# Reordering the weight prefetch queue between the mixer and the first expert blocks, with one scratch buffer moved and two arrival semaphores merged

A Trainium2 kernel in raw Bass, reviewed for correctness before it was run.

## The reference

~~~python
import math
import jax, jax.numpy as jnp
from jax import lax
import numpy as np
D_MODEL = 1024
BATCH = 1
SEQ = 256
DEPTH = 1
CHUNK = 64
Q_BLOCK = 128
SSM_WIDTH = D_MODEL // 2
SSM_GROUP = 16
SSM_GROUPS = SSM_WIDTH // SSM_GROUP
SSM_STATE = 64
ATT_HEADS = 4
ATT_SUB_DIM = 64
ATT_V_DIM = 2 * ATT_SUB_DIM
ATT_QK_WIDTH = ATT_HEADS * 2 * ATT_SUB_DIM
ATT_V_WIDTH = ATT_HEADS * ATT_V_DIM
IN_WIDTH = SSM_WIDTH + 2 * ATT_QK_WIDTH + ATT_V_WIDTH + 2 * D_MODEL
N_EXPERTS = 32
TOP_K = 4
D_EXPERT = D_MODEL
SWIGLU_ALPHA = 1.702
SWIGLU_LIMIT = 7.0
MOE_BLOCK = 256
RMS_EPS = 1e-6
kernel_name = "hybrid_s5_diffattn_moe_block"
def rms_norm(x, g):
    xf = x.astype(jnp.float32)
    y = xf * lax.rsqrt(jnp.mean(xf * xf, axis=-1, keepdims=True) + RMS_EPS)
    return (y * g.astype(jnp.float32)).astype(x.dtype)
def _complex_linear_combine(left, right):
    a1r, a1i, b1r, b1i = left
    a2r, a2i, b2r, b2i = right
    ar = a2r * a1r - a2i * a1i
    ai = a2r * a1i + a2i * a1r
    br = a2r * b1r - a2i * b1i + b2r
    bi = a2r * b1i + a2i * b1r + b2i
    return (ar, ai, br, bi)
def s5_branch(u, a_re, a_im, log_dt, b_re, b_im, c_re, c_im, d_skip, w_glu, b_glu):
    f32 = jnp.float32
    bsz, seq, _ = u.shape
    ug = u.astype(f32).reshape(bsz, seq, SSM_GROUPS, SSM_GROUP)
    dt = jnp.exp(log_dt.astype(f32))[:, None]
    lr = a_re.astype(f32)
    li = a_im.astype(f32)
    mag = jnp.exp(lr * dt)
    abar_r = mag * jnp.cos(li * dt)
    abar_i = mag * jnp.sin(li * dt)
    den = lr * lr + li * li
    nr = abar_r - 1.0
    ni = abar_i
    coef_r = (nr * lr + ni * li) / den
    coef_i = (ni * lr - nr * li) / den
    br_ = b_re.astype(f32)
    bi_ = b_im.astype(f32)
    bbar_r = coef_r[..., None] * br_ - coef_i[..., None] * bi_
    bbar_i = coef_r[..., None] * bi_ + coef_i[..., None] * br_
    inp_r = jnp.einsum('blgh,gph->blgp', ug, bbar_r)
    inp_i = jnp.einsum('blgh,gph->blgp', ug, bbar_i)
    a_r = jnp.broadcast_to(abar_r, inp_r.shape)
    a_i = jnp.broadcast_to(abar_i, inp_i.shape)
    _, _, st_r, st_i = lax.associative_scan(
        _complex_linear_combine, (a_r, a_i, inp_r, inp_i), axis=1)
    y = (jnp.einsum('blgp,ghp->blgh', st_r, c_re.astype(f32))
         - jnp.einsum('blgp,ghp->blgh', st_i, c_im.astype(f32))
         + d_skip.astype(f32).reshape(SSM_GROUPS, SSM_GROUP) * ug)
    y = jax.nn.gelu(y.reshape(bsz, seq, SSM_WIDTH))
    y = y * jax.nn.sigmoid(y @ w_glu.astype(f32) + b_glu.astype(f32))
    return y.astype(u.dtype)
def diff_attention(q, k, v, q_g, k_g, lq1, lk1, lq2, lk2, subln_g, lambda_init):
    f32 = jnp.float32
    bsz, seq, _ = q.shape
    q = rms_norm(q.reshape(bsz, seq, ATT_HEADS, 2, ATT_SUB_DIM), q_g)
    k = rms_norm(k.reshape(bsz, seq, ATT_HEADS, 2, ATT_SUB_DIM), k_g)
    v = v.reshape(bsz, seq, ATT_HEADS, ATT_V_DIM)
    lam = (jnp.exp(jnp.sum(lq1.astype(f32) * lk1.astype(f32)))
           - jnp.exp(jnp.sum(lq2.astype(f32) * lk2.astype(f32))) + lambda_init)
    n_blocks = seq // Q_BLOCK
    q_blocks = q.reshape(bsz, n_blocks, Q_BLOCK, ATT_HEADS, 2, ATT_SUB_DIM).transpose(1, 0, 2, 3, 4, 5)
    key_chunk = jnp.arange(seq) // CHUNK
    scale = ATT_SUB_DIM ** -0.5
    def one_block(args):
        qblk, bi = args
        qpos = bi * Q_BLOCK + jnp.arange(Q_BLOCK)
        allowed = key_chunk[None, :] <= (qpos // CHUNK)[:, None]
        s = jnp.einsum('bqhtd,bkhtd->bhtqk', qblk, k).astype(f32) * scale
        p = jax.nn.softmax(jnp.where(allowed, s, -jnp.inf), axis=-1)
        w = p[:, :, 0] - lam * p[:, :, 1]
        return jnp.einsum('bhqk,bkhe->bqhe', w.astype(v.dtype), v)
    o = lax.map(one_block, (q_blocks, jnp.arange(n_blocks)))
    o = o.transpose(1, 0, 2, 3, 4).reshape(bsz, seq, ATT_HEADS, ATT_V_DIM)
    o = rms_norm(o, subln_g) * (1.0 - lambda_init)
    return o.reshape(bsz, seq, ATT_V_WIDTH)
def moe_ffn(hn, w_router, b_router, w_up, b_up, w_down, b_down):
    bsz, seq, dm = hn.shape
    xf = hn.reshape(-1, dm)
    n_tok = xf.shape[0]
    logits = (xf @ w_router + b_router).astype(jnp.float32)
    top_v, top_i = lax.top_k(logits, TOP_K)
    top_w = jax.nn.softmax(top_v, axis=-1)
    m = n_tok * TOP_K
    flat_e = top_i.reshape(-1)
    flat_tok = jnp.repeat(jnp.arange(n_tok, dtype=jnp.int32), TOP_K)
    flat_w = top_w.reshape(-1)
    order = jnp.argsort(flat_e)
    sorted_e = flat_e[order]
    counts = jnp.bincount(flat_e, length=N_EXPERTS)
    padded = ((counts + MOE_BLOCK - 1) // MOE_BLOCK) * MOE_BLOCK
    pad_end = jnp.cumsum(padded)
    pad_start = pad_end - padded
    start = jnp.cumsum(counts) - counts
    dest = pad_start[sorted_e] + jnp.arange(m) - start[sorted_e]
    n_rows = ((m + MOE_BLOCK - 1) // MOE_BLOCK) * MOE_BLOCK + N_EXPERTS * MOE_BLOCK
    n_blocks = n_rows // MOE_BLOCK
    row_tok = jnp.zeros((n_rows,), jnp.int32).at[dest].set(flat_tok[order])
    row_w = jnp.zeros((n_rows,), jnp.float32).at[dest].set(flat_w[order])
    block_e = jnp.minimum(
        jnp.searchsorted(pad_end, jnp.arange(n_blocks) * MOE_BLOCK, side='right'), N_EXPERTS - 1)
    xs = xf[row_tok].reshape(n_blocks, MOE_BLOCK, dm)
    def expert_block(args):
        xb, e = args
        hup = xb @ w_up[e] + b_up[e]
        glu = jnp.minimum(hup[:, 0::2], SWIGLU_LIMIT)
        lin = jnp.clip(hup[:, 1::2], -SWIGLU_LIMIT, SWIGLU_LIMIT)
        act = glu * jax.nn.sigmoid(SWIGLU_ALPHA * glu) * (lin + 1.0)
        return act @ w_down[e] + b_down[e]
    ys = lax.map(expert_block, (xs, block_e)).reshape(n_rows, dm)
    out = jnp.zeros_like(xf).at[row_tok].add(ys * row_w[:, None].astype(ys.dtype))
    return out.reshape(bsz, seq, dm)
def setup_inputs(seed: int = 0) -> dict:
    key = jax.random.key(seed)
    ks = jax.random.split(key, 32)
    f32 = jnp.float32
    def nrm(k, shape, scale):
        return jax.random.normal(k, shape, f32) * scale
    G, P, H, S = SSM_GROUPS, SSM_STATE, SSM_GROUP, SSM_WIDTH
    a_im_init = jnp.pi * jnp.arange(P, dtype=f32)
    return {
        "x": nrm(ks[0], (BATCH, SEQ, D_MODEL), 1.0),
        "norm1_g": 1.0 + nrm(ks[1], (DEPTH, D_MODEL), 0.02),
        "w_in": nrm(ks[2], (DEPTH, D_MODEL, IN_WIDTH), D_MODEL ** -0.5),
        "b_gate": nrm(ks[3], (DEPTH, 2 * D_MODEL), 0.01),
        "ssm_a_re": -0.5 + nrm(ks[4], (DEPTH, G, P), 0.01),
        "ssm_a_im": a_im_init + nrm(ks[5], (DEPTH, G, P), 0.01),
        "ssm_log_dt": jax.random.uniform(ks[6], (DEPTH, G), f32, math.log(1e-3), math.log(1e-1)),
        "ssm_b_re": nrm(ks[7], (DEPTH, G, P, H), (2 * H) ** -0.5),
        "ssm_b_im": nrm(ks[8], (DEPTH, G, P, H), (2 * H) ** -0.5),
        "ssm_c_re": nrm(ks[9], (DEPTH, G, H, P), (2 * P) ** -0.5),
        "ssm_c_im": nrm(ks[10], (DEPTH, G, H, P), (2 * P) ** -0.5),
        "ssm_d": nrm(ks[11], (DEPTH, S), 1.0),
        "ssm_w_glu": nrm(ks[12], (DEPTH, S, S), S ** -0.5),
        "ssm_b_glu": nrm(ks[13], (DEPTH, S), 0.01),
        "q_norm_g": 1.0 + nrm(ks[14], (DEPTH, ATT_SUB_DIM), 0.02),
        "k_norm_g": 1.0 + nrm(ks[15], (DEPTH, ATT_SUB_DIM), 0.02),
        "lambda_q1": nrm(ks[16], (DEPTH, ATT_SUB_DIM), 0.1),
        "lambda_k1": nrm(ks[17], (DEPTH, ATT_SUB_DIM), 0.1),
        "lambda_q2": nrm(ks[18], (DEPTH, ATT_SUB_DIM), 0.1),
        "lambda_k2": nrm(ks[19], (DEPTH, ATT_SUB_DIM), 0.1),
        "subln_g": 1.0 + nrm(ks[20], (DEPTH, ATT_V_DIM), 0.02),
        "w_proj_ssm": nrm(ks[21], (DEPTH, S, D_MODEL), S ** -0.5),
        "w_proj_att": nrm(ks[22], (DEPTH, ATT_V_WIDTH, D_MODEL), ATT_V_WIDTH ** -0.5),
        "w_out": nrm(ks[23], (DEPTH, D_MODEL, D_MODEL), D_MODEL ** -0.5),
        "norm2_g": 1.0 + nrm(ks[24], (DEPTH, D_MODEL), 0.02),
        "w_router": nrm(ks[25], (DEPTH, D_MODEL, N_EXPERTS), D_MODEL ** -0.5),
        "b_router": nrm(ks[26], (DEPTH, N_EXPERTS), 0.01),
        "w_up": nrm(ks[27], (DEPTH, N_EXPERTS, D_MODEL, 2 * D_EXPERT), D_MODEL ** -0.5),
        "b_up": nrm(ks[28], (DEPTH, N_EXPERTS, 2 * D_EXPERT), 0.01),
        "w_down": nrm(ks[29], (DEPTH, N_EXPERTS, D_EXPERT, D_MODEL), D_EXPERT ** -0.5),
        "b_down": nrm(ks[30], (DEPTH, N_EXPERTS, D_MODEL), 0.01),
    }
def reference(x, norm1_g, w_in, b_gate, ssm_a_re, ssm_a_im, ssm_log_dt, ssm_b_re, ssm_b_im,
              ssm_c_re, ssm_c_im, ssm_d, ssm_w_glu, ssm_b_glu, q_norm_g, k_norm_g,
              lambda_q1, lambda_k1, lambda_q2, lambda_k2, subln_g, w_proj_ssm, w_proj_att,
              w_out, norm2_g, w_router, b_router, w_up, b_up, w_down, b_down):
    split_at = [SSM_WIDTH,
                SSM_WIDTH + ATT_QK_WIDTH,
                SSM_WIDTH + 2 * ATT_QK_WIDTH,
                SSM_WIDTH + 2 * ATT_QK_WIDTH + ATT_V_WIDTH,
                SSM_WIDTH + 2 * ATT_QK_WIDTH + ATT_V_WIDTH + D_MODEL]
    h = x
    for l in range(DEPTH):
        lambda_init = 0.8 - 0.6 * math.exp(-0.3 * l)
        xn = rms_norm(h, norm1_g[l])
        z = xn @ w_in[l]
        u, q, k, v, g_ssm, g_att = jnp.split(z, split_at, axis=-1)
        y_ssm = s5_branch(u, ssm_a_re[l], ssm_a_im[l], ssm_log_dt[l], ssm_b_re[l], ssm_b_im[l],
                          ssm_c_re[l], ssm_c_im[l], ssm_d[l], ssm_w_glu[l], ssm_b_glu[l])
        y_att = diff_attention(q, k, v, q_norm_g[l], k_norm_g[l], lambda_q1[l], lambda_k1[l],
                               lambda_q2[l], lambda_k2[l], subln_g[l], lambda_init)
        gate_ssm = jax.nn.sigmoid(g_ssm + b_gate[l, :D_MODEL])
        gate_att = jax.nn.sigmoid(g_att + b_gate[l, D_MODEL:])
        mixed = gate_ssm * (y_ssm @ w_proj_ssm[l]) + gate_att * (y_att @ w_proj_att[l])
        h = h + mixed @ w_out[l]
        hn = rms_norm(h, norm2_g[l])
        h = h + moe_ffn(hn, w_router[l], b_router[l], w_up[l], b_up[l], w_down[l], b_down[l])
    return h
_drawn_inputs = setup_inputs
def setup_inputs(seed=0):
    import zlib
    import numpy as np
    out = dict(_drawn_inputs(seed))
    spreads = {}
    factors = {'b_gate': 8.0,
     'ssm_a_re': 64.0,
     'ssm_c_re': 3.117,
     'ssm_b_glu': 23.535,
     'k_norm_g': 3.022,
     'b_up': 8.0,
     'b_down': 8.0,
     'ssm_b_re': 2.988,
     'ssm_b_im': 3.91,
     'ssm_c_im': 8.0}
    for name, (base, spread) in spreads.items():
        noise = np.random.default_rng([zlib.crc32(name.encode()), seed]).standard_normal(out[name].shape)
        drawn = base * np.exp(spread * noise) if base else spread * noise
        out[name] = __import__('jax').numpy.asarray(drawn.astype(out[name].dtype))
    for name, factor in factors.items():
        out[name] = (out[name] * factor).astype(out[name].dtype)
    return out
~~~

## The kernel before

This version passed the check below.

Parts that the change does not touch are left out, as marked.

~~~python
import math
from contextlib import ExitStack
import concourse.bass as bass
from concourse import mybir
ALU = mybir.AluOpType
ACT = mybir.ActivationFunctionType
F32 = mybir.dt.float32
I32 = mybir.dt.int32
U32 = mybir.dt.uint32
AX = mybir.AxisListType.X
P = 128
D = 1024
TOK = 256
TT = TOK // P
KT = D // P
G, PS, H = 32, 64, 16
GG = G // 2
S = G * H
L = P // H
NC = TOK // L
HEADS, SUB = 4, 64
AW = HEADS * 2 * SUB
WIN = S + 3 * AW + 2 * D
CHUNK = 64
E, TOPK = 32, 4
SLOTS = 64
EXTRA = TOK * TOPK // (SLOTS + 1)
TURN = E // 2
ALPHA, LIMIT, EPS = 1.702, 7.0, 1e-6
LAMBDA_INIT = 0.8 - 0.6 * math.exp(0.0)
BIG = 1e30
ROUND = 1.5 * 2.0 ** 23
TWO_PI_1 = 6.28125
TWO_PI_2 = 0.0019350051879882812
TWO_PI_3 = 2 * math.pi - TWO_PI_1 - TWO_PI_2
PIECE = 256
PIECES = 25
LC = 3 * E
RING = 3
SEMS = """diag scale_ps ident a_in c_in b_in vec_in d_in lam_in dve_step pool_step x_sq x_var x_rs xn xT_ps xT dt aT_in
 aT_ps cT_ps trig sincos win_t cp_ready u_sb dram_out u_back q_sq v_sb qk_var qk_rs qk_tm wT_ps wT_sb
 kk_ps kk_sb kk_d m_zero m_in cp_zero U_ps U_sb st_ps st_sb sT_ps s_prev y_ps y_sb yT_ps gelu_sq
 gelu_w gelu_s yT glu_ps glu_s yg gate_sb qkT_ps qkT kz_fill score smax prob lam_e lam_n wt w_ps
 w_sb oT_ps o_sq o_ms o_var o_rs oT ps_ssm ps_att mixed h h_sq h_var h_rs wr_g hT_ps hT lg_ps top_e
 top_x gw rk_ps gT_ps gT bd_in bsel table_in table sel xr_ps xrow xg_ps xg swt_ps swT glu_sb
 sig act aT2_ps aT2 ysb summed up_used dn_used bup_used dsel fin fin_out wr_in loop_z u_turn
 ahead_in up_tail dn_tail wg gated first_rows row_left row_right cT g1_in gate_ps out_ps rank routed o_read row_used up_half warm row_in""".split()
def mixer_and_experts(nc, a, out):
    ctx = ExitStack()
    with ctx:
        KB = 256
        arena = ctx.enter_context(nc.sbuf_tensor("arena", [P, 207 * KB], F32))
        u_dram = nc.dram_tensor("u_scratch", (TOK, S), F32, kind="Internal").ap()
        table_dram = nc.dram_tensor("table_scratch", (P, 3), I32, kind="Internal").ap()
        def at(kb, *dims):
            n = 1
            for d in dims:
                n *= d
            o = int(kb * KB)
            v = arena[:, o:o + n]
            names = "abcd"[:len(dims)]
            if len(dims) > 1:
                v = v.rearrange(f"p ({' '.join(names)}) -> p {' '.join(names)}",
                                **{k: d for k, d in zip(names, dims)})
            return v
        UT, DT = KT // 2, KT // 4
        SHARED = UT - 2
        ORDER = (SHARED, *range(SHARED), SHARED + 1)
        ORDER_0 = (0, 2, 1, 3)
        ORDER_LAST = (*range(SHARED, UT), *range(SHARED))
        up_w = [[at(16 * j, 2, 2, D) for j in range(UT)] for _ in range(2)]
        up_w[1][SHARED:] = [at(kb, 2, 2, D) for kb in (104, 160)]
        dn_w = [[at(kb, 4, D) for kb in (64, 80)], [at(kb, 4, D) for kb in (176, 120)]]
        CW = 9 * H
        CR = at(0, GG, 2, CW)
        CI = at(18, GG, 2, CW)
        WR = at(36, GG, P)
        WI = at(44, GG, P)
        KK = at(36, 4, 2, P)
        WIN_M = at(52, GG, 2, P)
        MM = at(68, G, P)
        tA = at(68, GG, 9, H)
        tB = at(172, GG, 9, H)
        U = at(84, 8, 4, NC)
        uc = at(88, L, P)
        uc2 = at(92, 8, L, H)
        Y_sb = at(88, L, 4, 2, H)
        wg = at(68, 4, 4, P)
        u_tm = at(92, TT, S)
        S_sb = at(92, 4, 2, P)
        hx = at(96, TT, D)
        Rr, Ri = at(104, GG, NC), at(106, GG, NC)
        magz = at(108, GG, NC)
        bbr, bbi = at(110, GG, H), at(111, GG, H)
        oT = at(104, HEADS, TOK)
        o2 = at(108, HEADS, TOK)
        xnT = at(112, KT, TOK)
        xT = at(84, KT, TOK)
        diag = at(194, TT, P)
        x_scale = at(195, TOK)
        stream = [at(120 + 8 * i, 8, PIECE) for i in range(RING)]
        last_piece = at(112, 8, PIECE)
        gates = at(144, 16, TOK)
        x_junk = at(144, TT, D)
        c_sb = at(152, 2, 4, 2, PS)
        br_raw, bi_raw = at(156, GG, H), at(157, GG, H)
        q_tm, k_tm = at(160, TT, AW), at(164, TT, AW)
        yg = at(160, 4, TOK)
        ge1, ge2 = at(160, L, 4, NC), at(164, L, 4, NC)
        o_rs = at(164, HEADS, TOK)
        v_tm = at(168, TT, AW)
        qz = at(172, 2, HEADS, TOK)
        kz = at(180, 2, HEADS, TOK)
        mixT = at(144, KT, TOK)
        mtmp = at(108, 2, 2 * TOK)
        prob = at(188, 2, 2 * TOK)
        wmix = at(192, 2, TOK)
        wTs = at(194, 2, 2, P)
        cTr, cTi = at(188, GG, H), at(189, GG, H)
        Pr, Pi = at(190, GG, 9), at(190.75, GG, 9)
        Vr, Vi = at(191.5, GG, L), at(192, GG, L)
        scratch = [at(184 + i, GG, H) for i in range(4)]
        scratch_2 = [at(192 + i, GG, H) for i in range(4)]
        It = at(52, 4, GG, NC)
        Spr, Spi = at(196, GG, NC), at(198, GG, NC)
        dB, dd = at(196, 4, 2, H), at(197, 4, 2, H)
        yT = at(196, 4, TOK)
        ident = at(200, P)
        ones = at(200.5, P)
        ltri = at(201, P)
        iota = at(201.5, 5 * SLOTS)
        tq = at(202.75, TOK)
        tk = at(203.75, TOK)
        e_rows = at(204.75, E)
        hsel = at(205, H)
        small = at(205.0625, 496)
        def sm(o, *dims):
            n = 1
            for d in dims:
                n *= d
            v = small[:, o:o + n]
            names = "abc"[:len(dims)]
            if len(dims) > 1:
                v = v.rearrange(f"p ({' '.join(names)}) -> p {' '.join(names)}",
                                **{k: d for k, d in zip(names, dims)})
# ... lines 146 to 165 left out
        rinv = sm(284, 2, 2)
        warm = sm(288, 1)
        hv = sm(454, TT)
        hrs = sm(456, TT)
# ... lines 170 to 204 left out
        gw = at(203.5, TT, 2, E)
        rank = at(149, TT, E)
        cnt = at(204, E)
        ovf = at(204.125, E)
# ... lines 209 to 219 left out
        B = [ctx.enter_context(nc.psum_tensor(f"bank{i}", [P, 512], F32)) for i in range(8)]
        s = {n: ctx.enter_context(nc.semaphore(n)) for n in SEMS}
        x_in = [ctx.enter_context(nc.semaphore(f"x{t}_in")) for t in range(TT)]
        last_in = ctx.enter_context(nc.semaphore("last_piece_in"))
        slot_in = [ctx.enter_context(nc.semaphore(f"slot{i}_in")) for i in range(RING)]
        up_in = [[ctx.enter_context(nc.semaphore(f"up{i}_in")) for i in range(UT)]] * 2
        up_in[1] = up_in[0][:SHARED] + [ctx.enter_context(nc.semaphore(f"up{i}_in_odd")) for i in range(SHARED, UT)]
        dn_in = [[ctx.enter_context(nc.semaphore(f"dn{i}_in_{parity}")) for i in range(DT)]
                 for parity in ("even", "odd")]
        piece_used = ctx.enter_context(nc.semaphore("piece_used"))
        bup_in = ctx.enter_context(nc.semaphore("bup_in"))
        def slot_of(i):
            return last_piece if i == PIECES - 1 else stream[i % RING]
        def halves(i):
            return slot_of(i).rearrange("p a b -> p (a b)").rearrange("p (k n) -> p k n", k=4)
# ... lines 235 to 267 left out
        def _(sp):
            def load_up_tile(b, e, parity, j):
                sp.dma_start(up_w[parity][j],
                             w_up[bass.ds(e, 1), 2 * P * j:2 * P * (j + 1), :]
                             .rearrange("o (p r) (h n) -> p (o r) h n", r=2, h=2)).then_inc(up_in[parity][j], 16)
            def load_dn(b, e, parity, j):
                sp.dma_start(dn_w[parity][j],
                             w_dn[bass.ds(e, 1), 4 * P * j:4 * P * (j + 1), :]
# ... lines 276 to 285 left out
            for i in range(16):
# ... lines 287 to 311 left out
                    skip = a["ssm_d"][0:1, :].rearrange("o (i q n) -> o q i n", i=4, q=4)
                    for q in range(4):
                        sp.dma_start(dB[32 * q:32 * q + 32].rearrange("p i t h -> p i (t h)"),
                                     skip[:, q].to_broadcast([32, 4, 2 * H])).then_inc(s["d_in"], 16)
                if i == 5:
                    sp.dma_start(bgate, a["b_gate"][0].rearrange("(n p) -> p n", p=P),
                                 allow_slow_non_contiguous=True).then_inc(s["vec_in"], 16)
                    sp.dma_start(subg, a["subln_g"][0].rearrange("(p o) -> p o", o=1)).then_inc(s["vec_in"], 16)
                if i == 6:
                    for t in range(4):
                        sp.dma_start(bglu[32 * t:32 * t + 32],
                                     a["ssm_b_glu"][0][P * t:P * t + P].rearrange("(q r) -> r q", q=4),
                                     allow_slow_non_contiguous=True).then_inc(s["vec_in"], 16)
                if i == 7:
                    for t in range(2):
                        for dst, name in ((qg, "q_norm_g"), (kg, "k_norm_g")):
                            sp.dma_start(dst[64 * t:64 * t + 64], a[name][0].rearrange("(p o) -> p o", o=1))\
                              .then_inc(s["vec_in"], 16)
            def load_piece(i):
                sp.wait_ge(piece_used, 16 if i == PIECES - 1 else i - RING + 1)
                for dst, src in piece(i):
                    sp.dma_start(dst, src).then_inc(last_in if i == PIECES - 1 else slot_in[i % RING], 16)
            def load_row(dst, e, r, j=0):
                return sp.dma_start(dst, w_up[e, 2 * P * j:2 * P * (j + 1), :]
                                    .rearrange("(p r) (h n) -> r p h n", r=2, h=2)[r])
            def load_ahead_part(q):
                sp.dma_start(ahead_row[q], w_up[1, 0:2 * P, 512 * q:512 * q + 512]
                             .rearrange("(p r) n -> r p n", r=2)[0]).then_inc(s["ahead_in"], 16)
            sp.wait_ge(s["y_ps"], 2)
            load_up_tile(0, 0, 0, 0)
            load_up_tile(0, 0, 0, 1)
            load_piece(16)
            load_up_tile(0, 0, 0, 2)
            load_piece(17)
            load_up_tile(0, 0, 0, 3)
            load_piece(18)
            sp.wait_ge(s["yT_ps"], 2)
            load_dn(0, 0, 0, 1)
            load_piece(PIECES - 1)
            sp.wait_ge(s["wt"], 8)
            load_dn(1, 1, 1, 0)
            load_piece(19)
            load_dn(0, 0, 0, 0)
            load_piece(20)
            load_piece(21)
            sp.wait_ge(s["oT"], 1)
            load_up_tile(1, 1, 1, SHARED + 1)
            load_piece(22)
            load_piece(23)
            sp.wait_ge(s["mixed"], 4)
            load_row(up_w[1][SHARED][:, 0], 1, 0, SHARED).then_inc(s["row_in"], 16)
            load_ahead_part(3)
            for q in range(4):
                sp.dma_start(bup[E * q:E * q + E], b_up[:, 512 * q:512 * q + 512]).then_inc(bup_in, 16)
            sp.wait_ge(s["out_ps"], 3)
            load_dn(1, 1, 1, 1)
            sp.wait_ge(s["out_ps"], 5)
            load_row(up_w[1][SHARED][:, 1], 1, 1, SHARED).then_inc(up_in[1][SHARED], 16)
            load_ahead_part(2)
            sp.wait_ge(s["lg_ps"], 2)
            for q in range(2):
                load_ahead_part(q)
            def load_up(b, e, parity, order=ORDER):
                for k in range(SHARED):
                    sp.wait_ge(s["up_used"], UT * b - UT + order.index(k) + 1)
                    load_up_tile(b, e, parity, k)
            def load_ahead(b, e, parity):
                sp.wait_ge(s["up_used"], UT * b - UT)
                for k in range(SHARED, UT):
                    load_up_tile(b, e, parity, k)
            def load_downs(b, e, parity):
                for j in range(DT):
                    sp.wait_ge(s["dn_used"], DT * b - 2 * DT + j + 1)
                    load_dn(b, e, parity, j)
            def expert_of(b):
                return sp.value_load(table_row[0:1, bass.ds(3 * b, 1)], min_val=0, max_val=E - 1)
            sp.wait_ge(s["row_used"], 1)
            load_row(up_w[1][0][:, 0], 1, 1).then_inc(s["ahead_in"], 16)
            sp.wait_ge(s["up_used"], 1)
            load_row(up_w[0][0][:, 1], 2, 1).then_inc(up_in[0][0], 16)
            for nth, j in enumerate(ORDER_0[1:]):
                sp.wait_ge(s["up_used"], nth + 2)
                if j < SHARED:
                    load_up_tile(1, 1, 1, j)
                else:
                    load_up_tile(2, 2, 0, j)
            load_downs(2, 2, 0)
            sp.wait_ge(s["up_used"], UT + ORDER.index(0) + 1)
            load_row(up_w[0][0][:, 0], 2, 0).then_inc(up_in[0][0], 16)
            sp.wait_ge(s["up_used"], UT + ORDER.index(1) + 1)
            load_up_tile(2, 2, 0, 1)
            load_ahead(3, 3, 1)
            load_downs(3, 3, 1)
            load_up(3, 3, 1)
            load_ahead(4, 4, 0)
            load_downs(4, 4, 0)
            sp.wait_ge(s["table_in"], 16)
            fourth_last = sp.value_load(table_row[0:1, 2:3], min_val=E - 4, max_val=E + EXTRA - 3)
            last_b = fourth_last + 3
            with sp.Fori(4, TURN, 2) as b:
                this, after, later = expert_of(b), expert_of(b + 1), expert_of(b + 2)
                after_up = expert_of(b + 1)
                load_up(b, this, 0)
                load_ahead(b + 1, after, 1)
                load_downs(b + 1, after, 1)
                load_up(b + 1, after_up, 1)
                load_ahead(b + 2, later, 0)
                load_downs(b + 2, later, 0)
            load_up(TURN, expert_of(TURN), 0)
            load_ahead(TURN + 1, expert_of(TURN + 1), 1)
            with sp.Fori(TURN + 1, last_b, 2) as b:
                this, after, later = expert_of(b), expert_of(b + 1), expert_of(b + 2)
                after_up = expert_of(b + 1)
                load_up(b, this, 1)
                load_downs(b, this, 1)
                load_ahead(b + 1, after, 0)
                load_up(b + 1, after_up, 0)
                load_downs(b + 1, after, 0)
                load_ahead(b + 2, later, 1)
            last = expert_of(last_b)
            sp.wait_ge(s["up_used"], UT * last_b - UT + ORDER_LAST.index(0) + 1)
            load_up_tile(last_b, last, 1, 0)
            sp.wait_ge(s["up_used"], UT * last_b - UT + ORDER_LAST.index(1) + 1)
            for r, arrived in enumerate((s["up_tail"], up_in[1][1])):
                sp.dma_start(up_w[1][1][:, r], w_up[bass.ds(last, 1), 2 * P:4 * P, :]
                             .rearrange("o (p r) (h n) -> r p (o h) n", r=2, h=2)[r]).then_inc(arrived, 16)
            sp.wait_ge(s["dn_used"], DT * last_b - 2 * DT + 1)
            load_dn(last_b, last, 1, 0)
            sp.wait_ge(s["dn_used"], DT * last_b - 2 * DT + 2)
            for half, arrived in enumerate((s["dn_tail"], dn_in[1][1])):
                sp.dma_start(dn_w[1][1][:, 2 * half:2 * half + 2], w_dn[bass.ds(last, 1), 4 * P:8 * P, :]
                             .rearrange("o (p q r) n -> q p (o r) n", q=2, r=2)[half]).then_inc(arrived, 16)
# ... lines 444 to 450 left out
        def _(pool):
            steps = [0]
            def link(ins):
                steps[0] += 1
                ins.then_inc(s["pool_step"], 1)
                pool.wait_ge(s["pool_step"], steps[0])
            pool.memset(warm, 0.0).then_inc(s["warm"], 1)
            pool.wait_ge(s["warm"], 1)
            pool.memset(ones, 1.0)
            link(pool.memset(ident, 0.0))
# ... lines 461 to 533 left out
        def _(pe):
            def piece_arrived(i):
                if i == PIECES - 1:
                    pe.wait_ge(last_in, 16)
                    return
# ... lines 539 to 551 left out
            def z_piece(i, tokens, bank, t):
                piece_arrived(i)
                for k in range(4):
                    last = pe.matmul(B[bank][:, :], tokens[:, 4 * (i % 2) + k, P * t:P * t + P],
                                     halves(i)[:, k, :], start=(i % 2 == 0 and k == 0),
                                     stop=(i % 2 == 1 and k == 3))
                if t == TT - 1:
                    last.then_inc(piece_used, 1)
# ... lines 560 to 575 left out
            for i in range(2, 8):
                if i == 4:
                    pe.wait_ge(s["cT"], 1)
                for t in range(TT):
                    z_piece(i, xnT, 2 * (i // 2) + t, t)
            def gate_tile(n):
# ... lines 582 to 587 left out
                for k in range(KT):
                    last = pe.matmul(B[n % 2][:, 0:TOK], slot_of(i)[:, k, P * (n % 2):P * (n % 2) + P],
                                     xnT[:, k, :], start=(k == 0), stop=(k == KT - 1))
                last.then_inc(s["gate_ps"] if n % 2 == 0 else piece_used, 1)
            for n in (0, 1):
                gate_tile(n)
# ... lines 594 to 681 left out
            def turn_w(u):
                h, t = units[u]
                pe.wait_ge(s["wt"], u + 1)
                transposes([(B[2 + u % 2][:, P * j:P * j + P], wmix[:, u % 2, P * j:P * j + P])
                            for j in range(t + 1)]).then_inc(s["w_ps"], 1)
# ... lines 687 to 696 left out
            def glu():
                pe.wait_ge(s["wg"], 1)
                pe.wait_ge(s["yT"], 2)
                for q2 in range(4):
# ... lines 701 to 729 left out
            for n in range(KT):
# ... lines 731 to 734 left out
                if n == 4:
                    pe.wait_ge(s["o_read"], 2)
                for q in range(4):
                    if n == 0 and q != 1:
# ... lines 739 to 781 left out
            def logits(t, half):
                pe.wait_ge(s["wr_g"], 1)
                pe.wait_ge(s["hT"], 2 * t + half + 1)
                for k in range(4 * half, 4 * half + 4):
                    if t == 1 and k == 6:
                        pe.wait_ge(s["hT"], 5)
                    last = pe.matmul(B[6 + t][:, 0:LC], hT[:, k, :], wr[:, k, :],
# ... lines 789 to 791 left out
            def ranks(t):
                o = B[6]
                pe.wait_ge(s["routed"], t + 1)
                if t == 0:
                    pe.matmul(o[:, E:2 * E], ones, R1[:, 0:E], start=True, stop=False, skip_group_check=True)
# ... lines 797 to 806 left out
            for t in range(TT):
                for i in range(21, PIECES):
                    piece_arrived(i)
                    c = i - 21
                    if t == 0 and c < 2:
                        pe.wait_ge(s["mixed"], 2 * c + 2)
                    if t == 1 and c >= 2:
                        for half in range(2):
                            for k in range(4):
                                if c == 3 and half == 1 and k == 2:
                                    turn_last(0)
                                last = pe.matmul(B[0 if half else 3][:, 0:256], mixT[:, 4 * (c - 2) + k, P:2 * P],
                                                 halves(i)[:, k, 256 * half:256 * half + 256],
                                                 start=(c == 2 and k == 0), stop=(c == 3 and k == 3))
                            if c == 3:
                                last.then_inc(s["out_ps"], 1)
                                if half == 0:
                                    logits(1, 0)
# ... lines 825 to 828 left out
                    for k in range(4):
                        last = pe.matmul(B[2 * t + c // 2][:, :], mixT[:, 4 * (c % 2) + k, P * t:P * t + P],
                                         halves(i)[:, k, :], start=(c % 2 == 0 and k == 0),
                                         stop=(c % 2 == 1 and k == 3))
                    if c % 2 == 1:
                        last.then_inc(s["out_ps"], 1)
                    if t == 1 and c == 0:
                        turn_h(0, 0)
                        turn_h(0, 1)
                    elif t == 1 and c == 1:
                        logits(0, 0)
                        logits(0, 1)
            def gather_first(t, columns=range(2)):
                pe.wait_ge(s["sel"], t + 1)
                for j in columns:
# ... lines 844 to 847 left out
                    if t == TT - 1:
                        last.then_inc(s["first_rows"], 1)
            def turn_first(j):
                pe.wait_ge(s["row_right"] if j else s["row_left"], 1)
                transposes([(B[2 + j][:, P * r:P * r + P], xrow[:, P * (2 * j + r):P * (2 * j + r) + P])
                            for r in range(2)]).then_inc(s["xg_ps"], 1)
# ... lines 854 to 876 left out
                    for n in range(2):
                        r = slice(64 * n, 64 * n + 64)
                        product = pe.matmul(B[4 + 2 * t + n][:, :], turned[r, t, :], y_s[r, :], start=False,
                                            stop=last, skip_group_check=True)
                        if last:
                            product.then_inc(s["summed"], 1)
            def turn_selection(b):
                pe.wait_ge(s["dsel"], b + 1)
                transposes([(B[3][:, P * t:P * t + P], selw[:, t, :]) for t in range(TT)])\
                    .then_inc(s["swt_ps"], 1)
            def turn_weights():
                pe.wait_ge(s["gw"], 1)
                transposes([(B[3][0:2 * E, P * t:P * t + P], gw[:, t].rearrange("p n e -> p (n e)")) for t in range(TT)]).then_inc(s["gT_ps"], 1)
            def weighted_biases():
                pe.wait_ge(s["gT"], 1)
                pe.wait_ge(s["bd_in"], 32)
                for t in range(TT):
                    for n in range(2):
                        rows = slice(E * n, E * n + E)
                        pe.matmul(B[4 + 2 * t + n][:, :], gwT[rows, P * t:P * t + P], bdn[rows, :],
                                  start=True, stop=False, skip_group_check=True)
            def expert_block(b, parity, first=False, ahead=False, next_to_last=False, last_block=False):
                pe.wait_ge(s["xg"], 1 if first else b + 2)
                order = ORDER_0 if first else ORDER_LAST if last_block or next_to_last else ORDER
                for j in order:
                    if first and j == 1:
                        pe.wait_ge(s["xg"], 2)
                    if last_block and j == order[-1]:
                        pass
                    elif j < SHARED:
                        if ahead and j == 0:
                            pe.wait_ge(s["ahead_in"], 80)
                        else:
                            pe.wait_ge(up_in[parity][j], 16 * b + 16)
                    else:
                        if ahead and j == SHARED:
                            pe.wait_ge(s["row_in"], 16)
                        pe.wait_ge(up_in[parity][j], 8 * b + (8 if parity else 16))
                    by_row = [(r, n) for r in range(2) for n in range(2)]
                    by_bank = [(r, n) for n in range(2) for r in range(2)]
                    rows = [[up_w[parity][j][:, r, q // 2, 512 * (q % 2):512 * (q % 2) + 512] for q in range(4)]
                            for r in range(2)]
                    if ahead and j == 0:
                        rows = [ahead_row, rows[0]]
                    if last_block and j == order[-1]:
                        by_bank = by_row
                        pe.wait_ge(s["up_tail"], 16)
                    for r, n in (by_bank if j == order[-1] else by_row):
                        if last_block and j == order[-1] and (r, n) == (1, 0):
                            pe.wait_ge(up_in[parity][j], 16 * b + 16)
                        for h in range(2):
                            last = pe.matmul(B[n][64 * h:64 * h + 64, :], xg[:, 2 * j + r, :],
                                             rows[r][2 * h + n],
                                             start=False, stop=(j == order[-1] and r == 1),
                                             skip_group_check=True)
                        if first and j == 0 and (r, n) == by_row[1]:
                            last.then_inc(s["row_used"], 1)
                        if j == order[-1] and (r, n) == (1, 0):
                            last.then_inc(s["up_half"], 1)
                    last.then_inc(s["up_used"], 1)
                    if last_block and j == order[1]:
                        pe.wait_ge(s["ysb"], b)
                        turn_selection(b)
                    if first and j == ORDER_0[1]:
                        turn_weights()
                if first:
                    pe.wait_ge(s["gT"], 1)
                elif last_block:
                    scatter(tokens=(0,))
                else:
                    pe.wait_ge(s["ysb"], b)
                    scatter()
                if not last_block:
                    turn_selection(b)
                    gather(b + 2)
# ... lines 952 to 955 left out
                if last_block:
                    scatter(tokens=(1,))
                if not last_block:
                    pe.wait_ge(s["glu_sb"], 2 * b + 2)
                    up_bias(b + 1)
                    turn_rows(b + 2)
                pe.wait_ge(s["aT2"], b + 1)
                for k in range(KT):
                    if last_block and k == KT - 4:
                        pe.wait_ge(s["dn_tail"], 16)
                    elif k % 4 == 0 or (last_block and k == KT - 2):
                        pe.wait_ge(dn_in[parity][k // 4], 8 * b + (8 if parity else 16))
                    for n in range(2):
# ... lines 969 to 982 left out
            last_b = fourth_last + 3
            expert_block(1, 1, ahead=True)
            expert_block(2, 0)
            with pe.Fori(3, last_b - 2, 2) as b:
# ... lines 987 to 994 left out
        def _(act):
            act.dma_start(g1, a["norm1_g"][0].rearrange("(k p) -> p k", p=P),
                          allow_slow_non_contiguous=True).then_inc(s["g1_in"], 16)
            act.wait_ge(s["warm"], 1)
            act.activation(warm, warm, ACT.Sqrt)
            for t in range(TT):
                act.wait_ge(x_in[t], 16)
# ... lines 1002 to 1034 left out
            def gate(n):
                if n % 2 == 0:
                    act.wait_ge(s["gate_ps"], n // 2 + 1)
                else:
                    act.wait_ge(piece_used, 9 + n // 2)
# ... lines 1040 to 1078 left out
            def softmax(u):
                t = u % 2
                act.wait_ge(s["smax"], u + 1)
                if u >= 2:
                    act.wait_ge(s["wt"], u - 1)
                for sub in range(2):
                    act.activation(probs(u, sub), B[2 + u % 2][:, TOK * sub:TOK * sub + P * (t + 1)], ACT.Exp,
# ... lines 1086 to 1094 left out
            def turned_w_glu():
                act.wait_ge(s["y_ps"], 2)
                act.wait_ge(slot_in[16 % RING], 16 * sum(len(piece(j)) for j in range(16 % RING, 17, RING)))
                for q in range(4):
                    last = act.activation(wg[:, q].rearrange("p c (t r) -> p c t r", t=4),
                                          pv(16)[:, q, :].rearrange("p (t c r) -> p c t r", t=4, c=4), ACT.Copy)
                last.then_inc(s["wg"], 1)
            def gelu_sigmoid():
                for m in range(2):
# ... lines 1104 to 1174 left out
            h_scale(1)
            act.wait_ge(s["first_rows"], 1)
            act.activation(xrow.rearrange("q (j r p) -> q j r p", j=2, r=2)[:, 0],
                           B[2][:, 0:256].rearrange("q (p r) -> q r p", r=2), ACT.Copy).then_inc(s["row_left"], 1)
            act.wait_ge(s["top_e"], 1)
            for t in range(TT):
# ... lines 1181 to 1212 left out
        def _(dve):
# ... lines 1214 to 1219 left out
            def turned(t, half):
                dve.wait_ge(s["xT_ps"], 2 * t + half + 1)
                TTo(xT[:, 4 * half:4 * half + 4, P * t:P * t + P],
                    B[2 * t + half][:, :].rearrange("p (k n) -> p k n", k=4),
                    g1[:, 4 * half:4 * half + 4].unsqueeze(2).to_broadcast([P, 4, P]), ALU.mult)\
                    .then_inc(s["xT"], 1)
            dve.wait_ge(s["g1_in"], 16)
            for t in range(TT):
                for half in range(2):
# ... lines 1229 to 1256 left out
            for ri, dst in enumerate((cTr, cTi)):
                dve.wait_ge(s["cT_ps"], ri + 1)
                v = B[5 + ri][:, :].rearrange("p (g t h) -> p g t h", t=2, h=H)
                for t in range(2):
                    last = dve.tensor_copy(dst[64 * t:64 * t + 64], v[64 * t:64 * t + 64, :, t, :])
            last.then_inc(s["cT"], 1)
            dve.wait_ge(s["cT"], 1)
            def cmul(outr, outi, ar, ai, br, bi, shape, room=scratch):
                n = 1
# ... lines 1266 to 1426 left out
            def difference(u):
# ... lines 1428 to 1434 left out
                link(TS(wu, probs(u, 1), rinv[:, u % 2, 1:2], None, ALU.mult))
                STT(wu, probs(u, 0), rinv[:, u % 2, 0:1], wu, ALU.mult, ALU.add).then_inc(s["wt"], 1)
            for h in range(HEADS):
                row_max(2 * h)
# ... lines 1439 to 1458 left out
            for m in range(2):
                dve.wait_ge(s["o_ms"], m + 1)
                TS(o_rs[:, 2 * m:2 * m + 2, :].rearrange("p a b -> p (a b)"), B[2 + m][:, :],
                   1.0 / P, EPS, ALU.mult, ALU.add).then_inc(s["o_read"], 1)
            dve.wait_ge(s["o_read"], 2)
            dve.reciprocal(o_rs, o_rs).then_inc(s["o_var"], 1)
            link(TS(lamv[:, 5:6], subg, 1.0 - LAMBDA_INIT, None, ALU.mult))
# ... lines 1466 to 1493 left out
            def h_add(t, n):
                dve.wait_ge(s["out_ps"], 2 * t + n + 1)
                TTo(hx[:, t, 512 * n:512 * n + 512], hx[:, t, 512 * n:512 * n + 512],
                    B[2 * t + n][:, :], ALU.add).then_inc(s["h"], 1)
            def h_add_quarter(quarter):
                c = 256 * quarter
                dve.wait_ge(s["out_ps"], 4 + quarter)
                TTo(hx[:, 1, 512 + c:768 + c], hx[:, 1, 512 + c:768 + c], B[0 if quarter else 3][:, 0:256], ALU.add)\
                    .then_inc(s["h"], 1)
# ... lines 1503 to 1511 left out
            def best_of(t):
# ... lines 1513 to 1517 left out
                link(TTo(one_k[:, t], iota_e.unsqueeze(2).to_broadcast([P, E, TOPK]),
                         top_i[:, t, 0:TOPK].unsqueeze(1).to_broadcast([P, E, TOPK]), ALU.is_equal))
                dve.tensor_reduce(R1[:, E * t:E * t + E], one_k[:, t], AX, ALU.add).then_inc(s["routed"], 1)
            h_add(0, 0)
            h_add(0, 1)
# ... lines 1523 to 1525 left out
            def ranked(t):
                dve.wait_ge(s["rk_ps"], t + 1)
                STT(rank[:, t], B[6][:, E * t:E * t + E], 1.0, R1[:, E * t:E * t + E], ALU.add, ALU.mult)\
                    .then_inc(s["rank"], 1)
                dve.wait_ge(s["rank"], t + 1)
                TS(selg[:, t, :], iota[:, 0:SLOTS], rank[:, t, 0:1], hrs[:, t:t + 1], ALU.is_equal, ALU.mult)\
                    .then_inc(s["sel"], 1)
# ... lines 1533 to 1555 left out
            def expert_block(b, this, after):
# ... lines 1557 to 1566 left out
                for n in range(2):
                    if n == 0:
                        dve.wait_ge(s["up_half"], b + 1)
                    else:
                        dve.wait_ge(s["up_used"], UT * b + UT)
                    v = B[n][:, :].rearrange("p (j r two) -> p two r j", r=4, two=2)
                    TS(part(glu_t, n), v[:, 0], LIMIT, None, ALU.min)
                    TS(part(lin_t, n), v[:, 1], LIMIT, -LIMIT, ALU.min, ALU.max).then_inc(s["glu_sb"], 1)
                    dve.wait_ge(s["glu_sb"], 2 * b + n + 1)
                    STT(part(lin_t, n), part(lin_t, n), 1.0, part(glu_t, n), ALU.add, ALU.mult)\
                        .then_inc(s["gated"], 1)
                for n in range(2):
                    dve.wait_ge(s["gated"], 2 * b + n + 1)
                    dve.wait_ge(s["sig"], 2 * b + n + 1)
                    last = TTo(part(act_s, n), part(lin_t, n), part(sig_t, n), ALU.mult)
                last.then_inc(s["act"], 1)
                if after is not None:
                    gathered(b + 2)
            dve.wait_ge(s["first_rows"], 2)
            dve.tensor_copy(xrow.rearrange("q (j r p) -> q j r p", j=2, r=2)[:, 1],
                            B[3][:, 0:256].rearrange("q (p r) -> q r p", r=2)).then_inc(s["row_right"], 1)
            for j in range(2):
                dve.wait_ge(s["xg_ps"], j + 1)
# ... lines 1590 to 1651 left out
_INS = ["x", "norm1_g", "w_in", "b_gate", "ssm_a_re", "ssm_a_im", "ssm_log_dt", "ssm_b_re", "ssm_b_im",
# ... lines 1653 to 1655 left out
def kernel(**inputs):
# ... lines 1657 to 1661 left out
    for name in _INS:
        v = np.ascontiguousarray(inputs[name])
        arrays[f"in_{name}"] = v
        aps[name] = nc.dram_tensor(f"in_{name}", v.shape, mybir.dt.from_np(v.dtype), kind="ExternalInput").ap()
    out = nc.dram_tensor("out_y", (1, TOK, D), F32, kind="ExternalOutput").ap()
# ... lines 1667 to 1670 left out
~~~

## The change

The change reorders the SP queue's weight loads so that the pieces for the projections arrive ahead of expert weights that are needed later. Expert 1's first down tile is now loaded after mixing, and `mtmp` takes over part of that tile's space in the meantime. The separate `row_in` semaphore is folded into `ahead_in`, which block 1 awaits once, at its first tile. Block 3's first unshared up tile is fetched as soon as block 1 has finished with that buffer.

~~~diff
--- before.py
+++ after.py
@@ -43,9 +43,9 @@
  gelu_w gelu_s yT glu_ps glu_s yg gate_sb qkT_ps qkT kz_fill score smax prob lam_e lam_n wt w_ps
  w_sb oT_ps o_sq o_ms o_var o_rs oT ps_ssm ps_att mixed h h_sq h_var h_rs wr_g hT_ps hT lg_ps top_e
  top_x gw rk_ps gT_ps gT bd_in bsel table_in table sel xr_ps xrow xg_ps xg swt_ps swT glu_sb
  sig act aT2_ps aT2 ysb summed up_used dn_used bup_used dsel fin fin_out wr_in loop_z u_turn
- ahead_in up_tail dn_tail wg gated first_rows row_left row_right cT g1_in gate_ps out_ps rank routed o_read row_used up_half warm row_in""".split()
+ ahead_in up_tail dn_tail wg gated first_rows row_left row_right cT g1_in gate_ps out_ps rank routed o_read row_used up_half warm""".split()
 def mixer_and_experts(nc, a, out):
     ctx = ExitStack()
     with ctx:
         KB = 256
@@ -111,9 +111,9 @@
         v_tm = at(168, TT, AW)
         qz = at(172, 2, HEADS, TOK)
         kz = at(180, 2, HEADS, TOK)
         mixT = at(144, KT, TOK)
-        mtmp = at(108, 2, 2 * TOK)
+        mtmp = at(176, 2, 2 * TOK)
         prob = at(188, 2, 2 * TOK)
         wmix = at(192, 2, TOK)
         wTs = at(194, 2, 2, P)
         cTr, cTi = at(188, GG, H), at(189, GG, H)
@@ -338,32 +338,31 @@
                 sp.dma_start(ahead_row[q], w_up[1, 0:2 * P, 512 * q:512 * q + 512]
                              .rearrange("(p r) n -> r p n", r=2)[0]).then_inc(s["ahead_in"], 16)
             sp.wait_ge(s["y_ps"], 2)
             load_up_tile(0, 0, 0, 0)
+            load_piece(16)
             load_up_tile(0, 0, 0, 1)
-            load_piece(16)
+            load_piece(17)
             load_up_tile(0, 0, 0, 2)
-            load_piece(17)
+            load_piece(18)
             load_up_tile(0, 0, 0, 3)
-            load_piece(18)
+            load_piece(PIECES - 1)
+            load_piece(19)
             sp.wait_ge(s["yT_ps"], 2)
             load_dn(0, 0, 0, 1)
-            load_piece(PIECES - 1)
-            sp.wait_ge(s["wt"], 8)
-            load_dn(1, 1, 1, 0)
-            load_piece(19)
-            load_dn(0, 0, 0, 0)
             load_piece(20)
-            load_piece(21)
             sp.wait_ge(s["oT"], 1)
             load_up_tile(1, 1, 1, SHARED + 1)
+            load_piece(21)
+            load_dn(0, 0, 0, 0)
             load_piece(22)
             load_piece(23)
             sp.wait_ge(s["mixed"], 4)
-            load_row(up_w[1][SHARED][:, 0], 1, 0, SHARED).then_inc(s["row_in"], 16)
+            load_row(up_w[1][SHARED][:, 0], 1, 0, SHARED).then_inc(s["ahead_in"], 16)
             load_ahead_part(3)
             for q in range(4):
                 sp.dma_start(bup[E * q:E * q + E], b_up[:, 512 * q:512 * q + 512]).then_inc(bup_in, 16)
+            load_dn(1, 1, 1, 0)
             sp.wait_ge(s["out_ps"], 3)
             load_dn(1, 1, 1, 1)
             sp.wait_ge(s["out_ps"], 5)
             load_row(up_w[1][SHARED][:, 1], 1, 1, SHARED).then_inc(up_in[1][SHARED], 16)
@@ -395,13 +394,16 @@
                     load_up_tile(1, 1, 1, j)
                 else:
                     load_up_tile(2, 2, 0, j)
             load_downs(2, 2, 0)
+            sp.wait_ge(s["up_used"], UT + ORDER.index(SHARED) + 1)
+            load_up_tile(3, 3, 1, SHARED)
             sp.wait_ge(s["up_used"], UT + ORDER.index(0) + 1)
             load_row(up_w[0][0][:, 0], 2, 0).then_inc(up_in[0][0], 16)
             sp.wait_ge(s["up_used"], UT + ORDER.index(1) + 1)
             load_up_tile(2, 2, 0, 1)
-            load_ahead(3, 3, 1)
+            sp.wait_ge(s["up_used"], 2 * UT)
+            load_up_tile(3, 3, 1, SHARED + 1)
             load_downs(3, 3, 1)
             load_up(3, 3, 1)
             load_ahead(4, 4, 0)
             load_downs(4, 4, 0)
@@ -903,15 +905,13 @@
                         pe.wait_ge(s["xg"], 2)
                     if last_block and j == order[-1]:
                         pass
                     elif j < SHARED:
-                        if ahead and j == 0:
-                            pe.wait_ge(s["ahead_in"], 80)
-                        else:
+                        if not (ahead and j == 0):
                             pe.wait_ge(up_in[parity][j], 16 * b + 16)
                     else:
                         if ahead and j == SHARED:
-                            pe.wait_ge(s["row_in"], 16)
+                            pe.wait_ge(s["ahead_in"], 16 * 6)
                         pe.wait_ge(up_in[parity][j], 8 * b + (8 if parity else 16))
                     by_row = [(r, n) for r in range(2) for n in range(2)]
                     by_bank = [(r, n) for n in range(2) for r in range(2)]
                     rows = [[up_w[parity][j][:, r, q // 2, 512 * (q % 2):512 * (q % 2) + 512] for q in range(4)]
~~~

## The check

The check is the build for the chip, then a run in the instruction-level simulator with its race detector on. The run must end, and the outputs must be finite and agree with the reference within bounds. The ways it can end:

A. it passes
B. a data race: two accesses to the same memory (SBUF, PSUM or DRAM) that nothing orders, a PSUM bank conflict among them
C. a semaphore race: a wait that different increments can meet, or an increment or clear that is not ordered with a wait and can change what the wait sees
D. deadlock or hang: instructions wait on each other for ever, whether the build finds the cycle, the simulator stops, or the run times out
E. NaN or inf turns up in an output or on the way
F. wrong values: finite, but they differ from the reference by more than the check allows
G. a read of memory that was never written or still holds another tile's data, or an access out of bounds
H. the build refuses the kernel: no space, an operand or instruction that the hardware rules do not allow, or a check of the builder such as low-precision accumulation
I. the chip stops the program with an error

## The review, before the run

The SP order decides which guards each DMA inherits, so each moved load is checked against the bytes it overwrites.

**`ahead_in`.** Four `load_ahead_part` calls, the `up_w[1][SHARED][:, 0]` row and the `up_w[1][0][:, 0]` row give 6 × 16 = 96. PE waits for `16 * 6`, the full total, so no subset can satisfy it. `ORDER` is (2, 0, 1, 3), so the wait at j=2 also covers j=0. The last of these loads needs only `row_used`, from block 0. Safe.

**Early `load_up_tile(3, 3, 1, SHARED)`.** It waits for `up_used` ≥ 4+0+1 = 5, which is block 1's j=2, the last reader of 104–120 KB. `up_in[1][2]` goes 16, then 32, and block 3 waits for 8·3+8 = 32. Tile 3 still waits for `2 * UT` = 8. Block 1's own loads are all queued earlier, so there is no cycle. Safe.

**`mtmp` at 176–180.** It lies on the second half of `qz`. Score reads finish before the softmax chain that leads to mixing. `load_dn(1,1,1,0)` (176–192) now follows `mixed` ≥ 4, the guard that protected the old `mtmp` from the row load into 104–112. Safe.

**`load_piece(PIECES - 1)` into 112–120.** It needs `piece_used` ≥ 16, so all z and gate reads of `xnT` are done. Dropping the earlier `yT_ps` wait exposes no visible buffer.

**`load_piece(19)` without `wt` ≥ 8.** It still needs `piece_used` ≥ 17, so piece 16 has been consumed. `load_dn(0,0,0,0)` over `wg` (68–76) comes after `load_piece(21)`, so `piece_used` ≥ 19. Safe.

**Progress.** Piece 19 waits for the GLU, and piece 20 for piece 17. Pieces 21–24 are all queued before any `out_ps` wait. No cycle found.

**Least trusted: `load_up_tile(1, 1, 1, SHARED + 1)`.** It writes 160–176, which contains `yg = at(160, 4, TOK)` (160–164), the SSM projection's operand.

Before the change the queue ran `load_piece(20)`, `load_piece(21)`, wait `oT`, then this load. `load_piece(21)` waits for `piece_used` ≥ 21−3+1 = 19. By the piece sizes, 16 is the GLU weight and 17–18 are the two 512-column halves of the SSM projection. A count of 19 therefore meant that PE had finished reading `yg`.

Now `load_piece(21)` comes after the tile. The guards left are `load_piece(20)`, `piece_used` ≥ 18 (first half only), and `oT` ≥ 1.

`oT` does not appear to cover the second half. PE runs `for n in range(KT)` and holds at `if n == 4: pe.wait_ge(s["o_read"], 2)`. The same `o_read` starts DVE's `dve.reciprocal(o_rs, o_rs).then_inc(o_var)`, the ACT root and the scaling that raises `oT`. The two paths fork at `o_read`: 16 matmuls for n = 4..7 still read `yg` on one side, and a three-step DVE/ACT chain runs on the other. Nothing shown makes `oT` wait for those matmuls.

The 2 MB DMA can thus write 160–164 while PE reads it. PE's later `oT` wait orders PE after DVE, not SP after PE. The Trainium skill's "DMA: Bandwidth & Descriptors" page says semaphore waits happen on the issuing sequencer before dispatch, so SP's missing wait is not made up elsewhere.

The one escape is in left-out DVE lines: if all four SSM gate products, with their waits, precede the `oT` scaling, the order exists. That would delay attention's critical path, and in-place gating can wait until after `oT`. The numerics are unchanged, so the race detector would report first.

Chances: A 0.34, B 0.56, C 0.03, D 0.03, E 0.01, F 0.02, G 0.005, H 0.005, I 0.0
Forecast: B

## The result

The version failed with a data race.

~~~text
RaceCondition: Single-core race (core 0)
WRITE(arena) without proper synchronization with prior op READ(arena) which is PE instruction #508, but this WRITE is only synchronized with PE instructions through #495. The current op is SDMA packets on HWDGE queue of SP (qSPDynamicHW) engines 0,1,2,3,4,5,6,7,8,9,10,11,12,13,14,15 (#95 on engine 0).
Prior Instruction I-1423 :  PE Matmult out=[dt.float32@bank3_set+256:[[512, 128], [1, 256]]] in=[dt.float32@arena_set+40960:[[52992, 128], [1, 256]], dt.float32@arena_set+31104:[[52992, 128], [1, 128]]] start_tensor_calc=True stop_tensor_calc=False tile_size=(128, 128) tile_position=(0, 0) 
Current Instruction I-171 :  SP DMACopy wait:S[oT]>=1 out=[dt.float32@arena_set+40960:[[52992, 128], [1, 4096]]] in=[dt.float32@in_w_up_set+3670016:[[4096, 128], [1, 4096]]] queue=qSPDynamicHW mode=Copy oob_is_err=True cce_op=AluOpType.bypass single_packet=False ant_dge_precooked=True  update:S[up3_in_odd]+=16
~~~

## The repair

A later version passed the same check. Against the failing version:

~~~diff
--- before.py
+++ after.py
@@ -344,22 +344,22 @@
             load_piece(17)
             load_up_tile(0, 0, 0, 2)
             load_piece(18)
             load_up_tile(0, 0, 0, 3)
             load_piece(PIECES - 1)
             load_piece(19)
             sp.wait_ge(s["yT_ps"], 2)
             load_dn(0, 0, 0, 1)
             load_piece(20)
+            load_dn(0, 0, 0, 0)
+            load_piece(21)
             sp.wait_ge(s["oT"], 1)
             load_up_tile(1, 1, 1, SHARED + 1)
-            load_piece(21)
-            load_dn(0, 0, 0, 0)
             load_piece(22)
             load_piece(23)
             sp.wait_ge(s["mixed"], 4)
             load_row(up_w[1][SHARED][:, 0], 1, 0, SHARED).then_inc(s["ahead_in"], 16)
             load_ahead_part(3)
             for q in range(4):
                 sp.dma_start(bup[E * q:E * q + E], b_up[:, 512 * q:512 * q + 512]).then_inc(bup_in, 16)
             load_dn(1, 1, 1, 0)
             sp.wait_ge(s["out_ps"], 3)
~~~

## Why

**What collided.** The tool's offsets identify both sides. One KB unit of the arena is 256 floats, so `arena_set+40960` is 40960 / 256 = 160. The write covers 4096 floats per partition, 160 to 176. Its semaphore `up3_in_odd` and its source offset agree: 3670016 = 1·1024·2048 + 768·2048, which is expert 1, tile 3. This is `load_up_tile(1, 1, 1, SHARED + 1)`.

The read takes 256 floats at the same start, which is the first row of `yg = at(160, 4, TOK)`. Its other operand is at 31104 = 30720 + 384, inside `stream[0]` at 120. Pieces use slot `i % RING`, and 18 % 3 = 0. Column 384 is the last 128-wide block of a 512-column half. So PE #508 fits the second half of the SSM projection, at n = 7, q = 0. `start_tensor_calc=True` agrees with q = 0.

**The missing order.** Before the change the SP queue ran `load_piece(20)`, `load_piece(21)`, the `oT` wait, then the tile. `load_piece(21)` carries `sp.wait_ge(piece_used, ...)` with 21 − 3 + 1 = 19, meaning piece 18 has been consumed and with it the last reads of `yg`. The tile load inherited that guard from its place in the queue.

The change moved `load_piece(21)` behind the tile. What remained was `load_piece(20)`, with `piece_used` ≥ 18 (piece 17, the first half), and `oT` ≥ 1.

**The tool's numbers.** If each n issues four SSM matmuls and waits take no PE number, n = 7, q = 0 at #508 puts n = 4, q = 0 at #496. #495 is then the last matmul of n = 3. That is exactly where `piece_used` = 18 leaves SP, and "only synchronized with PE instructions through #495" says so. `oT` adds nothing for n = 4 to 7. Those matmuls and the chain that raises `oT` both proceed from `o_read`, and by the report the chain does not wait for those matmuls.

**The repair.** The line that matters is `load_piece(21)` moved above `sp.wait_ge(s["oT"], 1)` and the tile load. SP now passes `piece_used` ≥ 19 before it issues the tile, so all reads of `yg` come first. This is a real ordering through a semaphore that PE raises, not a silenced check. It restores the relative order of the passing version.

`load_dn(0, 0, 0, 0)` moved as well, but it writes 64 to 80 and does not touch `yg`. Its new place before `load_piece(21)` plays no part in the cure. The other edits of the failing version stay in the repaired one, which passed. Among them are `mtmp` at 176, `row_in` merged into `ahead_in`, the later `load_dn(1, 1, 1, 0)`, the earlier `load_piece(PIECES - 1)`, and the split of `load_ahead(3, 3, 1)`. None of them was the fault.

**Not settled.** The body of the projection loop and the `oT` lines are partly left out, so the four-per-n count is an inference that fits the numbers. The bound #495 may come through `piece_used`, through `oT`, or both. Why the tool names #508 rather than #496 is not shown; #508 would be the last reader of that row of `yg`.

## On a chip

It could do harm on a chip too: the DMA could overwrite `yg` with expert weights while PE still reads it, giving a wrong SSM projection with no error. The Trainium skill's "Trainium Architecture — The Big Picture" page says the engines run in parallel and meet only through semaphores, and the code has no semaphore between these two accesses. Whether the bytes would actually land that early was not run.

## The review in hindsight

The review was right, and it named the load, the buffer and the lost guard. The deciding step was to treat a guard as a property of queue position: "`load_piece(21)` waits for `piece_used` ≥ 21−3+1 = 19", and afterwards "The guards left are `load_piece(20)`, `piece_used` ≥ 18 (first half only), and `oT` ≥ 1."

It then tested whether `oT` could stand in, using the visible fork at `o_read`, and kept open the left-out lines that might have closed the gap. On the count above, the tool's boundary at #495 falls just before the 16 matmuls for n = 4..7 that the review called exposed, and its flagged read at n = 7 falls inside them.

No real flaw shows. Apart from the place of `load_dn(0, 0, 0, 0)`, which the repair moved, the places it marked safe, such as the `ahead_in` total of 96 and the new place of `mtmp`, remained in the version that passed.

## What to carry to other kernels

When DMA issues are reordered on one queue, list for each load whose predecessors changed, whether or not its own line moved, the waits that earlier entries performed on its behalf. A load may depend on a wait written inside its neighbour. For each destination, find the last reads and writes of every buffer that overlaps it, and compute the semaphore values that prove them done. A semaphore from a parallel chain, as `oT` was here, does not prove this merely because both chains start from the same event.
